# A change to a kernel

A Trainium2 kernel in raw Bass. Each change is traced through the code before it is run; then its result is given, and at the end why.

## The inputs

From the reference program:

~~~python
D_MODEL = 1024
BATCH = 1
SEQ = 256
DEPTH = 1
CHUNK = 64
N_ATTN_HEADS = 8
HEAD_DIM = 64
D_ATTN = N_ATTN_HEADS * HEAD_DIM
D_LRU = D_MODEL - D_ATTN
N_LRU_BLOCKS = 8
LRU_BLOCK = D_LRU // N_LRU_BLOCKS
CONV_WIDTH = 4
LRU_C = 8.0
N_IDX_HEADS = 8
IDX_DIM = 64
TOPK_MAX = 256
Q_BLOCK = 128
NUM_BUCKETS = 32
MAX_DISTANCE = 128
D_FF = 2816
N_MOD = 9
EPS = 1e-6
SPLIT_SIZES = (D_ATTN, D_ATTN, D_ATTN, N_IDX_HEADS * IDX_DIM, IDX_DIM, N_IDX_HEADS, D_LRU, D_LRU)
D_IN = sum(SPLIT_SIZES)
DEPTH_2 = 2
GRID_W = 64
CTX_LEN = 256
N_MIXERS = 3
ROPE_THETA = 10000.0
NEG_INF = -1e30
MLA_V = 64
MLA_HEADS = D_MODEL // MLA_V
MLA_NOPE = 64
MLA_ROPE = 32
MLA_QK = MLA_NOPE + MLA_ROPE
MLA_Q_LORA = 12 * MLA_V
MLA_KV_LORA = 4 * MLA_V
DIFF_HD = 64
DIFF_HEADS = D_MODEL // (2 * DIFF_HD)
DIFF_WIDTH = DIFF_HEADS * 2 * DIFF_HD
SWA_HD = 64
SWA_HEADS = D_MODEL // SWA_HD
SWA_KV_HEADS = 4
SWA_GROUP = SWA_HEADS // SWA_KV_HEADS
WINDOW = 128
PEER_HEADS = 8
PEER_KEYS = 128
def setup_inputs(seed=0):
    out = dict(first_inputs(seed))
    for name, value in second_inputs(seed + 1).items():
        if name != "x":
            out[name + "_2"] = value
    return out
def setup_inputs(seed=0):
    import zlib
    import numpy as np
    out = dict(_drawn_inputs(seed))
    spreads = {}
    factors = {'lru_conv_b': 3.784,
     'lru_b_a': 8.0,
     'lru_b_i': 8.0,
     'ffn2_post_g': 3.282,
     'norm_mix_2': 8.0,
     'norm_ffn_2': 4.815,
     'mla_g_cq_2': 8.0,
     'mla_g_ckv_2': 8.0,
     'mla_g_q_2': 8.0,
     'mla_g_k_2': 8.0,
     'diff_g_q_2': 8.0,
     'diff_g_k_2': 8.0,
     'diff_g_sub_2': 8.0}
    for name, (base, spread) in spreads.items():
        noise = np.random.default_rng([zlib.crc32(name.encode()), seed]).standard_normal(out[name].shape)
        drawn = base * np.exp(spread * noise) if base else spread * noise
        out[name] = jnp.asarray(drawn.astype(out[name].dtype))
    for name, factor in factors.items():
        out[name] = (out[name] * factor).astype(out[name].dtype)
    return out
~~~

## The kernel

This version passes the check below. Parts that the changes do not touch are left out, as marked.

~~~python
from contextlib import ExitStack
import itertools
import numpy as np
import concourse.bass as bass
from concourse import mybir
F32 = mybir.dt.float32
F32R = mybir.dt.float32r
U32 = mybir.dt.uint32
I32 = mybir.dt.int32
ALU = mybir.AluOpType
ACT = mybir.ActivationFunctionType
AX = mybir.AxisListType
P = 128
# ... lines 14 to 26 left out
MLA_NOPE = 64
# ... lines 28 to 76 left out
    at, out = 0, {}
# ... lines 78 to 83 left out
class Signal:
    def __init__(self, sem, base):
        self.sem, self.base = sem, base
    def at(self, n):
        return n + self.base
class Chain:
    def __init__(self, eng, counted):
        self.eng, self.counted, self.n = eng, counted, 0
# ... lines 92 to 95 left out
class Core:
    def __init__(self, nc, ctx, io):
# ... lines 98 to 111 left out
        self.ones = sb("ones", [P, P])
# ... lines 113 to 133 left out
        self.ps = ctx.enter_context(nc.psum_tensor("ps", [P, 8, 512], F32))
# ... lines 135 to 156 left out
        at, width = COL_AT[name]
# ... lines 158 to 160 left out
        at, width = ROW_AT[name]
# ... lines 162 to 190 left out
def first(f, n):
    return isinstance(f, int) and f < n
def one(i):
    return bass.ds(i, 1) if not isinstance(i, int) else slice(i, i + 1)
PARTS = ((0, 0), (0, 1), (1, 0))
PARTS_BY_TOKENS = ((0, 0), (1, 0), (0, 1))
class SplitWeights:
    def __init__(self, k, g, n, at, bufs=2):
        self.k, self.g, self.n, self.bufs = k, g, n, bufs
        self.ahead = 0
        self.w = k.split_room(at, bufs, 2, TILES * P)
        self.highs = k.count_of("weights_high", n)
        self.used = k.count_of("weights_used", n)
    def skipped(self, c, early):
        return isinstance(c, int) and (c >= self.n or c < self.ahead and not early)
# ... lines 206 to 272 left out
class Setup(Stage):
    def __init__(self, k, side, lam):
        self.k, self.s, self.silu, self.lam = k, k.stage(), side.silu, lam
        self.cols_load = k.count_of("cols_load", 16)
        self.load = k.count_of("small_loads", 16)
        self.cond_high = k.count_of("cond_high", 1)
        self.cond_low = k.count_of("cond_low", 1)
        self.pair = k.count_of("pair_sum_ready", 1)
        self.x_load = k.x_load = k.count_of("x_loads", 16)
        self.late = k.late_load = k.count_of("late_loads", 16 * 3)
# ... lines 283 to 305 left out
    def gpsimd(self, pool):
        k = self.k
        pool.memset(k.eps[:], EPS)
        pool.memset(k.ones[:], 1.0).then_inc(k.ones_ready.sem, 1)
class Modulation(Stage):
    def __init__(self, k, setup):
        self.k, self.s, self.setup = k, k.stage(), setup
        self.rows_done = MOD_HEAD // 2
        self.copied = k.count_of("mod_rows_copied", self.rows_done)
        self.turned = k.count_of("mod_turned", self.rows_done)
        self.added = k.count_of("mod_added", self.rows_done)
        self.row = k.room(0, 2, 512)
        self.w = SplitWeights(k, FIRST["mod1"], MOD_HEAD, 6144, bufs=4)
    def scalar(self, act):
# ... lines 320 to 330 left out
        late = k.late_load
        act.dma_start(k.xT[:, :, SEQ:BOTH], io["ctxT"]).then_inc(late.sem, 16)
        act.dma_start(k.w_rope[:], io["w_rope"]).then_inc(late.sem, 16)
# ... lines 334 to 337 left out
        def turn(j):
            pe.wait_ge(self.copied.sem, self.copied.at(j + 1))
            if j == 0:
                pe.wait_ge(pair.sem, pair.at(1))
            if j >= 2:
                pe.wait_ge(self.added.sem, self.added.at(j - 1))
            for q in range(4):
                mm = pe.matmul(k.ps[:, 2 + j % 2, q:q + 1], self.row[0:2, j % 2, q * P:(q + 1) * P],
                               k.pair_sum[0:2, 0:1], start=True, stop=True)
            mm.then_inc(self.turned.sem, 1)
# ... lines 348 to 379 left out
class SideModulation:
    FIRST_BLOCK, MLA_FIRST, MLA_LATER, SECOND = range(4)
    def __init__(self, k):
# ... lines 383 to 396 left out
        self.steps = k.count_of("side_steps", sum(DT * len(c) for g in self.groups for _, _, c in g))
        self.work, self.totals = [], []
        n_tiles, n_steps = 0, 0
        for g, group in enumerate(self.groups):
            work, totals = [], []
            for layer, m, conds in group:
                mine = list(range(len(totals), len(totals) + len(conds)))
                totals += [[layer, m, cond, 0] for cond in conds]
# ... lines 405 to 415 left out
    def load(self, pool, g):
        for _ in self.loads(pool, g):
            pass
    def loads(self, pool, g):
        buffers = self.buffers[g]
        for i, (n, _) in enumerate(self.work[g]):
# ... lines 422 to 428 left out
    def begin(self, dve, g):
        def steps():
            for i, (n, ops) in enumerate(self.work[g]):
                w = self.buffers[g][i % 4]
                dve.wait_ge(self.loaded[i % 4].sem, self.loaded[i % 4].at(16 * (n // 4 + 1)))
                for total, cond, t, before, after in ops:
# ... lines 435 to 438 left out
                    else:
                        dve.wait_ge(self.steps.sem, self.steps.at(before))
# ... lines 441 to 443 left out
        self.todo, self.total = steps(), sum(len(ops) for _, ops in self.work[g])
# ... lines 445 to 449 left out
    def gains(self, dve, blocks=(), layer=None):
        k = self.k
        kinds = (("ffn1_pre", "ffn1_post", 0.5), ("mix_pre", "mix_post", 1.0), ("ffn2_pre", "ffn2_post", 0.5))
        for b, which in blocks:
            pre, post, half = kinds[b]
            at = (3 * b + 1) * DT
            if which == 0:
                dve.scalar_tensor_tensor(k.coef[:, b, 0, :], k.mod1[:, at:at + DT], 1.0, k.col(pre), ALU.add, ALU.mult)
            else:
                dve.scalar_tensor_tensor(k.coef[:, b, 1, :], k.mod1[:, at + DT:at + 2 * DT], half, k.col(post),
                                         ALU.mult, ALU.mult)
        if layer is not None:
            l, kind = layer
            name = ("norm_mix", "norm_ffn")[kind]
            for s in range(1 if (l, kind) == (1, 1) else 2):
# ... lines 465 to 473 stand in the diff
        self.added = side.k.count_of("side_added", 1)
        self.gained = side.k.count_of("side_gained", 1)
    def tensor(self, pe):
        side, k = self.side, self.side.k
        for n, i in enumerate(self.which):
            pe.wait_ge(side.steps.sem, side.steps.at(side.totals[self.g][i][3]))
            total = side.sums[self.g][i]
# ... lines 481 to 488 stand in the diff
        for n, i in enumerate(self.which):
            layer, m, cond, _ = side.totals[self.g][i]
            at = slice(m * DT, (m + 1) * DT)
            if layer is None:
                out, bias = k.mod1[:, at], k.col("b_ada", m * DT, DT)
            else:
                out, bias = k.mod2[:, layer, at, cond - 1], k.col("b_ada2", N_MOD2 * layer + m * DT, DT)
            turned = k.ps[:, self.bank, self.column + n * DT:self.column + (n + 1) * DT]
# ... lines 497 to 499 left out
        side.gains(dve, self.blocks, self.layer)
# ... lines 501 to 506 left out
class Norm(Stage):
    source = None
    split_before = False
    def __init__(self, k, parts, high=None, before=None, after=None, sq=None, late=None):
        self.late = late
        self.sq = k.hT if sq is None else sq
        self.k, self.s, self.parts, self.high, self.before, self.after = k, k.stage(), parts, high, before, after
        self.highs = k.count_of("norm_highs", DT * len(parts)) if high is not None else None
        self.lo, self.hi = parts[0][0], parts[-1][1]
        self.squares = k.count_of("norm_squares", DT)
        self.sums = k.count_of("norm_sums", 1)
        self.root = k.count_of("norm_root", 1)
        self.inverse = k.count_of("norm_inverse", 1)
        self.scaled = k.count_of("norm_scaled", DT * len(parts))
        self.written = k.count_of("norm_written", DT * len(parts) - 1)
# ... lines 522 to 526 left out
    def scalar(self, act):
        k, w = self.k, slice(self.lo, self.hi)
        for t in range(DT):
            self.source.wait_x(act, t)
# ... lines 531 to 535 left out
        for turn in (self.before, self.late):
# ... lines 537 to 539 left out
        for t in range(DT):
            for lo, hi, _, shift in self.parts:
                n += 1
                act.wait_ge(self.scaled.sem, self.scaled.at(n))
                out = k.hT if self.high is None else self.high
                last = act.activation(out[:, t, lo:hi], k.hT[:, t, lo:hi], ACT.Identity, bias=shift[:, t:t + 1])
                if self.high is not None:
                    last.then_inc(self.highs.sem, 1)
                else:
                    last.then_inc(self.written.sem if n < DT * len(self.parts) else k.stage_done, 1)
    def tensor(self, pe):
        k, w = self.k, slice(self.lo, self.hi)
        for t in range(DT):
# ... lines 553 to 558 stand in the diff
    def vector(self, dve):
        k = self.k
        k.enter(dve, self.s)
        T = self.hi - self.lo
        if self.following and not self.split_before:
            self.following.early_lows(dve)
        elif self.split_before and isinstance(self.source, PostNorm):
            self.following.low(dve, 1, 1, early=True)
        if self.before:
            self.before.vector(dve)
# ... lines 569 to 571 left out
        if self.late:
            self.late.vector(dve)
        def low(t):
            for p, (lo, hi, _, shift) in enumerate(self.parts):
# ... lines 576 to 580 left out
        for t in range(DT):
            for lo, hi, gain, _ in self.parts:
# ... lines 583 to 589 left out
        if self.after:
            self.after.vector(dve)
class PostNorm(Stage):
    ahead = source = None
    def __init__(self, k, gain, at, before, after=None):
        self.k, self.s, self.gain, self.before, self.after = k, k.stage(), gain, before, after
        self.y = k.ps[:, 2:6, :].rearrange("p b (two t) -> p (b two) t", two=2)
        self.sq = k.room(at, DT, SEQ)
        self.squares = k.count_of("norm_squares", DT)
        self.sums = k.count_of("norm_sums", 1)
        self.root = k.count_of("norm_root", 1)
        self.inverse = k.count_of("norm_inverse", 1)
        self.scaled = k.count_of("post_scaled", DT)
        self.x_ready = k.count_of("x_ready", DT - 1)
# ... lines 604 to 608 left out
    def scalar(self, act):
        k = self.k
        self.source.wait_output(act)
# ... lines 612 to 617 left out
            self.ahead.high(act, 1, 1, early=True)
    def tensor(self, pe):
        k = self.k
        if self.before:
            self.before.tensor(pe)
        for t in range(DT):
            pe.wait_ge(self.squares.sem, self.squares.at(t + 1))
            mm = pe.matmul(k.ps[:, 0, 0:SEQ], k.ones[:], self.sq[:, t, :], start=t == 0, stop=t == DT - 1)
# ... lines 626 to 631 stand in the diff
        if self.before:
            self.before.vector(dve)
        if self.ahead:
            self.ahead.low(dve, 0, 0, early=True)
        dve.wait_ge(self.root.sem, self.root.at(1))
        dve.reciprocal(k.rstd[:, 0:SEQ], k.root[:, 0:SEQ]).then_inc(self.inverse.sem, 1)
        dve.wait_ge(self.inverse.sem, self.inverse.at(1))
        def add(t):
# ... lines 640 to 648 left out
class FeedForward(Stage):
    BANKS = (0, 1, 6, 7)
    def __init__(self, k, name, h, side, group):
        self.k, self.s, self.h, self.side, self.group = k, k.stage(), h, side, group
        self.w = SplitWeights(k, FIRST[name + "_up"], FT + FT // 2, 0)
        self.act = k.split_room(8192 + 2048, 2, FT, SEQ)
        at = 10240 + 2 * FT * SEQ
        self.silu = k.room(at, 2, SEQ)
        self.raw = k.room(at + 2 * SEQ, 2, SEQ)
        self.silu_ready = k.count_of("ffn_silu", FT)
        self.hidden = k.count_of("ffn_hidden", FT)
        self.high = k.count_of("ffn_hidden_high", FT)
        self.low = k.count_of("ffn_hidden_low", FT)
# ... lines 662 to 748 left out
class Projections(Stage):
    ORDER = (7, 8, 6, 4, 5, 9, 10, 0, 1, 2, 3)
    CHUNKS = len(ORDER)
    def __init__(self, k, h, index, lru):
        self.k, self.s, self.h, self.index, self.lru = k, k.stage(), h, index, lru
        self.w = SplitWeights(k, FIRST["w_in"], self.CHUNKS + 2, k.mix.scratch)
        self.proj, self.v = k.mix.proj, k.mix.v
        self.copied = k.count_of("proj_copied", self.CHUNKS + 1)
    def wait_bank(self, pe):
        pe.wait_ge(self.lru.acts.sem, self.lru.acts.at(2))
    def tensor(self, pe):
        k, w = self.k, self.w
        early_products(pe, self.ready, w, self.h, lambda c, j: k.ps[:, c, j * SEQ:(j + 1) * SEQ], shared=True)
        for c in range(EARLY, self.CHUNKS):
# ... lines 763 to 772 left out
            if 4 <= c < 8:
# ... lines 774 to 776 left out
                self.index.products(pe, c - 4)
            elif c == 8:
# ... lines 779 to 790 left out
    def scalar(self, act):
# ... lines 792 to 794 left out
        act.wait_ge(self.ready.after.turned.sem, self.ready.after.turned.at(1))
        act.dma_start(k.lru_w[:], k.io["lru_w"]).then_inc(k.late_load.sem, 16)
        for c in range(self.CHUNKS):
# ... lines 798 to 803 left out
            elif 4 <= c < 8:
                self.index.relus_of(act, c - 4)
            elif c == 8:
                self.lru.sigmoids(act, 0)
            elif c == 9:
                self.lru.sigmoids(act, 1)
            elif c == 10:
# ... lines 811 to 814 left out
    def vector(self, dve):
# ... lines 816 to 819 left out
        for c in range(EARLY, self.CHUNKS + 2):
# ... lines 821 to 824 left out
            elif c == 5:
                lru.softplus(dve)
            elif 6 <= c < 10:
# ... lines 828 to 830 left out
            elif c == 10:
                index.best_of(dve, 0, 2, 6)
            elif c == 11:
                index.best_of(dve, 0, 6, 8)
                index.best_of(dve, 1, 0, 2)
            elif c == 12:
# ... lines 837 to 842 left out
class MixRoom:
    def __init__(self, k):
        self.proj = k.room(0, 22, SEQ)
        self.v = k.room(5632, 2, 512)
        self.mergedT = k.room(6656, DT, SEQ)
        self.scratch = 8704
        self.bias = k.room(18944, 2, HEADS1, SEQ)
        self.xl, self.ki, self.wi, self.qi, self.gl, self.q, self.kk = 0, 4, 5, 6, 10, 14, 18
class Recurrence:
    def __init__(self, k):
        self.k = k
        m, at = k.mix, 23040
        names = ("xc", "r", "i", "a", "b", "h", "gelu", "sq")
        self.t = {n: k.room(at + 1024 * j, 4, SEQ) for j, n in enumerate(names)}
        self.xl, self.gl = m.proj[:, m.xl:m.xl + 4, :], m.proj[:, m.gl:m.gl + 4, :]
        self.dve_chain = k.count_of("lru_dve_chain", 200)
        self.conv = k.count_of("lru_conv", 1)
        self.gates = k.count_of("lru_gates", 1)
        self.steps = k.count_of("lru_steps", 10)
        self.acts = k.count_of("lru_acts", 10)
        self.sums = k.count_of("lru_sums", 1)
        self.sp = k.small[:, 16:64].rearrange("p (a b) -> p a b", b=4)
# ... lines 865 to 938 left out
    def vector(self, dve, step):
# ... lines 940 to 943 left out
        elif step == 1:
            dve.scalar_tensor_tensor(t["b"], t["sq"], 1.0, t["b"], ALU.add, ALU.mult).then_inc(self.steps.sem, 1)
        elif step == 6:
            dve.wait_ge(self.acts.sem, self.acts.at(5))
            chain(dve.tensor_tensor(t["b"], t["b"], t["i"], ALU.mult))
        elif 7 <= step < 11:
# ... lines 950 to 953 left out
        elif step == 11:
            dve.tensor_tensor(t["h"], t["h"], t["gelu"], ALU.mult).then_inc(self.steps.sem, 1)
    def scalar(self, act, u):
# ... lines 957 to 960 left out
        elif u == 14:
            act.wait_ge(self.steps.sem, self.steps.at(4))
            act.activation(t["sq"], t["h"], ACT.Square).then_inc(self.acts.sem, 1)
    def tensor(self, pe):
        k, t = self.k, self.t
        pe.wait_ge(self.acts.sem, self.acts.at(6))
        for c in range(4):
            mm = pe.matmul(k.ps[:, 7, 0:SEQ], k.ones[:], t["sq"][:, c, :], start=c == 0, stop=c == 3)
# ... lines 969 to 981 left out
class Indexer:
    def __init__(self, k):
        self.k = k
        at = 6656
        self.score = k.room(at, 2, SEQ)
        self.best = k.room(at + 512, 2, 8)
        self.wi = k.room(at + 528, 2, HEADS1)
        self.relu = k.room(at + 1024, 4, SEQ)
        self.turned = k.count_of("index_weights_turned", 1)
        self.scores = k.count_of("index_scores", 16)
        self.relus = k.count_of("index_relus", 16)
        self.added = k.count_of("index_added", 17)
        self.dve_chain = k.count_of("index_dve_chain", 100)
    def place(self, u):
        return u // 4 % 2, u % 4 + u // 8 * 4
    def turn(self, pe):
        k, m = self.k, self.k.mix
        for q in range(2):
            mm = pe.transpose(k.ps[:, 2, q * 8:q * 8 + 8], m.proj[0:8, m.wi, q * P:(q + 1) * P], k.ident[0:8, 0:8])
        mm.then_inc(self.turned.sem, 1)
    def products(self, pe, group):
# ... lines 1003 to 1036 left out
    def best_of(self, dve, q, lo, hi):
# ... lines 1038 to 1044 left out
        for _ in range(lo, hi):
# ... lines 1046 to 1055 left out
class Unit:
    def __init__(self, q, keys, values, out, bias=None, weight=None, head=None, scale=None):
        self.scale = scale
        self.q, self.keys, self.values, self.out = q, keys, values, out
        self.bias, self.weight, self.head = bias, weight, head
        self.n = 128 * len(values)
        self.width = values[0].shape[-1]
class Attention(Stage):
    def __init__(self, k, units, at, scale=None, turn=None, turned=None, beside=None, side=None, paired=False):
        self.paired = paired
        self.beside, self.side = beside, side
        self.k, self.s, self.units, self.scale, self.turn, self.buf = k, k.stage(), units, scale, turn, turned
# ... lines 1068 to 1093 left out
    def bank(self, u):
# ... lines 1095 to 1115 left out
    def tensor(self, pe):
        k, units = self.k, self.units
        self.source.wait_bank(pe)
# ... lines 1119 to 1121 left out
        def score(u, n):
# ... lines 1123 to 1129 left out
            for i in range(u, u + n):
                x = units[i]
                pe.matmul(k.ps[:, self.bank(i), 0:x.n], x.q, x.keys, start=True, stop=True).then_inc(self.scores.sem, 1)
        def turn(u):
            x = units[u]
            pe.wait_ge(self.exps.sem, self.exps.at(u + 1))
            if u >= 2:
                pe.wait_ge(self.copies.sem, self.copies.at(u - 1))
            for j in range(x.n // P):
                mm = pe.transpose(k.ps[:, 2 + u % 2, j * P:(j + 1) * P], self.probs[:, u % 2, j * P:(j + 1) * P], k.ident)
            mm.then_inc(self.turns.sem, 1)
# ... lines 1141 to 1153 left out
        for step in range(-3, n):
            if step + 3 < n:
# ... lines 1156 to 1159 left out
                elif step % 2:
# ... lines 1161 to 1167 left out
    def scalar(self, act):
# ... lines 1169 to 1176 left out
        for u, x in enumerate(self.units):
# ... lines 1178 to 1182 left out
            src = k.ps[:, self.bank(u), 0:x.n] if x.bias is None else self.logits[:, u % 3, :]
# ... lines 1184 to 1190 left out
    def vector(self, dve):
# ... lines 1192 to 1196 left out
        def row_max(u):
# ... lines 1198 to 1201 left out
            src = k.ps[:, self.bank(u), 0:x.n]
# ... lines 1203 to 1254 left out
class TurnNormed(Stage):
    def __init__(self, k, lru):
        self.k, self.s, self.lru = k, k.stage(), lru
        self.moved = k.count_of("turn_moved", 1)
        self.sq = k.room(k.mix.scratch, 2, 512)
        self.ms, self.root, self.inv = (k.small[:, a:a + 2] for a in (90, 92, 94))
        self.squares = k.count_of("turn_squares", 3)
        self.scaled = k.count_of("turn_scaled", 3)
        self.turned = k.count_of("turn_turned", 1)
    def scalar(self, act):
        k, m = self.k, self.k.mix
        k.enter(act, self.s)
        for q in range(2):
            act.activation(self.sq[:, q, :], m.attn[:, q, :], ACT.Square,
                           accum_out=self.ms[:, q:q + 1]).then_inc(self.squares.sem, 1)
        act.wait_ge(self.squares.sem, self.squares.at(2))
        act.activation(self.root, self.ms, ACT.Sqrt, bias=k.eps[:, 0:1], scale=1.0 / 512).then_inc(self.squares.sem, 1)
# ... lines 1272 to 1295 left out
class OutProduct(Stage):
    def __init__(self, k, name, a):
        self.k, self.s, self.g, self.a = k, k.stage(), FIRST[name], a
# ... lines 1299 to 1315 left out
class Store(Stage):
    def __init__(self, k, columns=SEQ):
        self.k, self.s, self.columns = k, k.stage(), columns
        self.stored = k.count_of("output_stored", 16)
# ... lines 1320 to 1324 left out
class TokenProduct(Stage):
    def __init__(self, k, name, n_k, tiles, lhs, out, at=None, norm=None, steps={}, norm_rows={}, chain=None):
        self.norm, self.steps, self.norm_rows = norm, steps, norm_rows
        self.chain = chain or (norm and norm.chain)
        self.k, self.s, self.g, self.n_k, self.tiles = k, k.stage(), FIRST[name], n_k, tiles
        self.lhs, self.out, self.chunks = lhs, out, dict(CHUNKS)[name]
        self.w = SplitWeights(k, self.g, self.chunks, at) if at is not None else None
        self.even = [sum(t % 2 == 0 for ts in tiles[:n + 1] for t in ts) for n in range(len(tiles))]
        self.odd = [sum(t % 2 for ts in tiles[:n + 1] for t in ts) for n in range(len(tiles))]
        self.act_copied = k.count_of("rows_act_copied", self.even[-1])
        self.dve_copied = k.count_of("rows_dve_copied", self.odd[-1])
# ... lines 1336 to 1342 left out
        for at, (n, t) in enumerate(quads):
# ... lines 1344 to 1395 left out
    def vector(self, dve):
        self.k.enter(dve, self.s)
        chain = Chain(dve, self.chain) if self.norm else None
        def step(c):
            for name, j in self.steps.get(c, ((), ()))[1]:
                if name == "prepare":
                    self.norm.prepare(dve, chain)
                elif name == "sums":
                    self.norm.sums(dve, chain, j)
                elif name == "scale":
# ... lines 1406 to 1411 left out
class Latent(Stage):
    def __init__(self, k, latent, rope, side, gate):
        self.gate = gate
        self.k, self.s, self.g, self.side = k, k.stage(), FIRST["mla_down"], side
        self.latent, self.rope = latent, rope
        self.products = k.count_of("mla_rope_products", 1)
        self.copied = k.count_of("mla_latent_copied", 5)
    def tensor(self, pe):
# ... lines 1420 to 1434 left out
        mm.then_inc(self.products.sem, 1)
# ... lines 1436 to 1445 left out
    def scalar(self, act):
# ... lines 1447 to 1454 left out
        act.wait_ge(self.products.sem, self.products.at(1))
# ... lines 1456 to 1473 left out
class LatentNorm(Stage):
    def __init__(self, k, latent, sq, high, low):
        self.k, self.s, self.latent, self.sq, self.high, self.low = k, k.stage(), latent, sq, high, low
        self.normed = k.count_of("latent_normed", DT)
        self.highs = k.count_of("latent_highs", 6)
        self.parts = ((0, 6, "g_cq"), (6, 8, "g_ckv"))
        self.squares = k.count_of("norm_squares", DT)
        self.sums = k.count_of("norm_sums", 2)
        self.root = k.count_of("norm_root", 2)
        self.inverse = k.count_of("norm_inverse", 2)
        self.roots = (k.root, k.rstd)
        self.written = k.count_of("latent_written", 6)
# ... lines 1486 to 1491 left out
    def scalar(self, act):
        k = self.k
        for j, (lo, hi, _) in enumerate(self.parts):
            act.wait_ge(self.sums.sem, self.sums.at(j + 1))
            act.activation(self.roots[j][:], k.ps[:, j, :], ACT.Sqrt, bias=k.eps[:, 0:1],
                           scale=1.0 / (P * (hi - lo))).then_inc(self.root.sem, 1)
        for t in range(6):
            act.wait_ge(self.normed.sem, self.normed.at(t + 1))
            act.activation(self.high[:, t, :], self.latent[:, t, :], ACT.Copy).then_inc(self.highs.sem, 1)
    def tensor(self, pe):
        k = self.k
        for j, (lo, hi, _) in enumerate(self.parts):
            for t in range(lo, hi):
# ... lines 1505 to 1510 stand in the diff
        self.following.early_lows(dve)
        def low(t):
            dve.wait_ge(self.highs.sem, self.highs.at(t + 1))
            dve.tensor_tensor(self.low[:, t, :], self.latent[:, t, :], self.high[:, t, :].bitcast(F32), ALU.subtract)\
               .then_inc(self.written.sem, 1)
        for j, (lo, hi, gain) in enumerate(self.parts):
            dve.wait_ge(self.root.sem, self.root.at(j + 1))
            dve.reciprocal(self.roots[j][:], self.roots[j][:]).then_inc(self.inverse.sem, 1)
# ... lines 1519 to 1527 left out
class HeadNorm(Stage):
    def __init__(self, k, jobs, tmp_at, inside=None, side=None):
        self.k, self.jobs, self.tmp_at, self.side = k, jobs, tmp_at, side
        self.s = None if inside else k.stage()
        self.squared = k.count_of("head_squares", len(jobs))
        self.summed = k.count_of("head_summed", len(jobs))
        self.rooted = k.count_of("head_roots", len(jobs))
        self.chain = k.count_of(f"head_chain{inside or self.s}", 60)
        self.stats = []
        for j, (x, *_) in enumerate(jobs):
            n = x.shape[1] * x.shape[2]
            self.stats.append(k.small[:, 96 + 64 * j:96 + 64 * j + n])
    def tmp(self, j):
        _, tiles, heads, d = self.jobs[j][0].shape
# ... lines 1542 to 1552 left out
    def scale(self, dve, chain, j):
        x, gain, factor, _ = self.jobs[j]
        _, tiles, heads, d = x.shape
# ... lines 1556 to 1564 left out
    def rotate(self, dve, chain, j):
        x, _, _, (cos, sin, nf) = self.jobs[j]
        _, tiles, heads, d = x.shape
# ... lines 1568 to 1596 left out
class LatentHeads:
    GROUPS = ((0, 5), (5, 10), (10, 16))
    def __init__(self, k, q, keys, rope, tables, rooms, keys_room):
        self.k, self.q, self.keys, self.rope, self.tables = k, q, keys, rope, tables
        self.rooms, self.keys_tmp = rooms, k.room(keys_room, 4, MLA_HEADS, MLA_NOPE)
        self.free = k.hT[:].rearrange("p t n -> p (t n)")
        stats = k.small[:, 96:224]
        self.both = stats
        self.q_stat, self.k_stat = (stats[:, 64 * i:64 * i + 64].rearrange("p (t h) -> p t h", t=4) for i in range(2))
        self.gain = k.small[:, 288:384]
        self.rope_sum = k.small[:, 384:388]
        self.squared = k.count_of("latent_squares", 4)
        self.summed = k.count_of("latent_summed", 4)
        self.rooted = k.count_of("latent_roots", 2)
        self.chains = [k.count_of(f"latent_chain_{name}", 60) for name in ("q", "kv")]
# ... lines 1612 to 1626 left out
    def squares(self, act, j):
        source, out = (self.keys[:, :, :, 0:MLA_NOPE], self.keys_tmp) if j == 3 else self.group(j)[:2]
        act.activation(out, source, ACT.Square).then_inc(self.squared.sem, 1)
    def sums(self, dve, chain, j):
        dve.wait_ge(self.squared.sem, self.squared.at(j + 1))
        source, out = (self.keys_tmp, self.k_stat) if j == 3 else self.group(j)[1:]
        if j < 3:
            dve.tensor_reduce(out, source, AX.X, ALU.add).then_inc(self.summed.sem, 1)
            return
        chain(dve.tensor_reduce(out, source, AX.X, ALU.add))
# ... lines 1637 to 1640 left out
        at = 64 * (j - 2)
# ... lines 1642 to 1674 left out
class TurnTokens(Stage):
    def __init__(self, k, a, high, low):
        self.k, self.s, self.a, self.high, self.low = k, k.stage(), a, high, low
        self.turned = k.count_of("tokens_turned", DT)
        self.highs = k.count_of("turn_highs", DT)
        self.lows = k.count_of("turn_lows", DT - 1)
# ... lines 1681 to 1712 left out
class GatedProduct(Stage):
    def __init__(self, k, name, a, at, parts, side=None):
        self.k, self.s, self.a, self.parts, self.side = k, k.stage(), a, parts, side
        self.w = SplitWeights(k, FIRST[name], 4, at)
        self.x_ready = k.count_of("x_ready", DT - 1)
# ... lines 1718 to 1723 left out
    def tensor(self, pe):
        k, w = self.k, self.w
        T = self.a[0].shape[2]
# ... lines 1727 to 1757 left out
class DiffLambda:
    def __init__(self, k):
        self.k = k
        self.chained = k.count_of("lambda_chain", 2)
        self.exps = k.count_of("lambda_exps", 1)
        self.tmp = k.small[:, 256:384]
        self.sums = k.small[:, 384:386]
# ... lines 1765 to 1776 left out
def mla_stages(k, side, mla_gate, peer_gain):
# ... lines 1778 to 1788 left out
    stages += [
# ... lines 1790 to 1797 left out
        TokenProduct(k, "mla_ukv", 2, [four] * 4, lambda _, t, r: latent[:, 6 + t, tile(r)], kv_out,
# ... lines 1799 to 1813 left out
    stages.append(Attention(k, units, 20480, turn=heads, turned=turned, side=peer_gain))
# ... lines 1815 to 1846 left out
    stages.append(Attention(k, units, 18432, turn=heads, turned=turned, paired=True))
# ... lines 1848 to 1852 left out
class PeerQuery(Stage):
    def __init__(self, k, l, T, h, queries):
        self.k, self.s, self.T, self.h, self.q = k, k.stage(), T, h, queries
        self.w = SplitWeights(k, FIRST[f"peer{l}_q"], 8, 16384)
        self.l, self.kept = l, k.count_of("x_kept", 16)
        self.copied = k.count_of("peer_q_copied", 8)
# ... lines 1859 to 1892 left out
class PeerScores(Stage):
    def __init__(self, k, l, n, high, queries, scores):
        self.k, self.s, self.g, self.n, self.q, self.scores = k, k.stage(), FIRST[f"peer{l}_keys"], n, queries, scores
        self.products = k.count_of("peer_scores", n)
        self.copied = k.count_of("peer_scores_copied", n)
        self.high, self.moved = high, k.count_of("peer_high_moved", 1)
    def tensor(self, pe):
# ... lines 1900 to 1902 left out
        for j in range(self.n):
# ... lines 1904 to 1908 left out
            mm.then_inc(self.products.sem, 1)
    def scalar(self, act):
# ... lines 1911 to 1914 left out
        for j in range(self.n):
            act.wait_ge(self.products.sem, self.products.at(j + 1))
# ... lines 1917 to 1941 left out
class PeerTable(Stage):
    def __init__(self, k, l, T, half):
        self.k, self.s, self.l, self.T = k, k.stage(), l, T
        self.g, self.pairs = FIRST[f"peer{l}_{half}"], P // 2
        self.acts, self.gates = k.acts_dram[l], k.gates_dram[l]
        self.from_token = 0 if l else GATHERED
# ... lines 1948 to 1952 left out
    def next_load(self, sp, c, f, load):
        if not isinstance(c, int) or self.g + c + RING < N_RING:
            load(c + (self.g + RING), (self.g + f) % RING)
class GatheredHidden:
    def __init__(self, k, hidden):
# ... lines 1958 to 1974 left out
        self.buffer, self.before, last, uses = [], [], {}, {}
        for s in range(PAIRS):
            b = s % 5 if s < routing else (s - routing + routing % 5) % 7
            self.buffer.append(b)
            self.before.append(last.get(b))
# ... lines 1980 to 2000 left out
    def gpsimd(self, pool, pair):
        rows = self.k.io["u_rows"]
        while self.issued < PAIRS:
            s = self.issued
            before, b = self.before[s], self.buffer[s]
            ready = 8 if before is None else self.pair_of[before] + 1
# ... lines 2007 to 2010 left out
            if before is not None:
                pool.wait_ge(self.dotted.sem, self.dotted.at(before + 1))
            elif b >= 5:
# ... lines 2014 to 2052 left out
class PeerHidden(PeerTable):
    def __init__(self, k, l, T, scores, at):
        super().__init__(k, l, T, "u")
# ... lines 2056 to 2072 left out
        at = iter(np.cumsum([at + n * HC * P, 256, 256, 256, 2048, 128, 128, 128, 128, 128, 128, 2048, 512, 512, 512]).tolist())
        self.v, self.i = (k.room(next(at), HC, PEER_TOPK) for _ in range(2))
        next(at)
        self.sums = k.room(next(at), PEER_HEADS, PEER_TOPK * PEER_TOPK)
        self.sv, self.si, self.ia, self.ib, self.fa, self.fb = (k.room(next(at), PEER_HEADS, PEER_TOPK) for _ in range(6))
# ... lines 2078 to 2082 left out
        self.routes = [k.room(next(at), n, PAIRS) for _ in range(3)]
# ... lines 2084 to 2103 left out
        self.products = k.count_of("gate_products", lots)
# ... lines 2105 to 2108 left out
    def walk(self, eng, body, between=None, lots=None, after=None):
# ... lines 2110 to 2119 left out
        if after:
            after()
        if body:
            walk(eng, self.lots_to, self.pairs, 4, body)
    def sync(self, sp, load):
        k = self.k
        def body(c, f, i, step, halves=(0, 1)):
# ... lines 2127 to 2134 left out
            if isinstance(c, int) and c == self.pairs - 4:
                self.values.first_loads(sp)
        def piece(n, b):
# ... lines 2138 to 2140 left out
            sp.dma_start(self.gates[:, groups, b, :],
                         self.block[:, b % 2, rows, :].rearrange("column (group row) t -> column group (row t)", row=each))\
# ... lines 2143 to 2153 left out
        def after():
            for n in range(each, PIECES):
                piece(n, self.T // self.tokens - 1)
        self.walk(sp, body, lots=lots, after=after)
    def scalar(self, act):
# ... lines 2159 to 2164 left out
        def body(c, f, i, step, halves=(0, 1)):
            for j in halves:
# ... lines 2167 to 2174 left out
                if not isinstance(c, int) or c + 2 < self.pairs:
                    high(j, f + 2, i, step)
            if isinstance(c, int) and c == self.pairs - 2:
                self.values.high(act, 0, 0, 0, 4)
            if isinstance(c, int) and c == self.route_pairs - 2:
                act.wait_ge(self.shifted.sem, self.shifted.at(1))
                act.activation(self.routes[2], self.routes[2], ACT.Exp).then_inc(self.exps.sem, 1)
        def lots(c, f, i, step, halves=(0, 1)):
            u = c - self.route_pairs
            b = u // self.block_pairs
            for q in halves:
                act.wait_ge(self.products.sem, self.products.at(2 * u + q + 1))
# ... lines 2187 to 2214 left out
    def tensor(self, pe):
# ... lines 2216 to 2234 left out
        def turn():
            pe.wait_ge(self.cut.sem, self.cut.at(1))
            for route, out in zip(self.route_parts, self.parts):
                for j in range(self.T // P):
                    mm = pe.transpose(out[:, j * P:(j + 1) * P], route[:, j, :], self.ident_half)
            mm.then_inc(self.turns.sem, 1)
        def lots(c, f, i, step, halves=(0, 1)):
            for q in halves:
# ... lines 2243 to 2250 left out
                mm.then_inc(self.products.sem, 1)
# ... lines 2252 to 2296 left out
    def vector(self, dve):
# ... lines 2298 to 2323 left out
        def lots(c, f, i, step):
            for q in range(2):
                if not first(c, self.route_pairs + 1):
                    dve.wait_ge(self.products.sem, c * 2 + self.products.at(q - 1 - 2 * self.route_pairs))
# ... lines 2328 to 2338 left out
                if gather:
                    for _ in range(1 + q):
# ... lines 2341 to 2351 left out
class GatheredValues:
    def __init__(self, k, values, hidden):
        self.k, self.hidden = k, hidden
        rooms = [15872 + D * i for i in range(3)] + [23552, 24576]
        self.buffers = [k.room(at, D) for at in rooms]
        self.n = len(rooms)
        self.total = k.hT[:, 0:4, SEQ:BOTH]
        self.rows = k.io["weights"].rearrange("k p (two n) -> (k p two) n", two=2)
        self.first = FIRST_CHUNK["peer0_v"] * P * 2 * D
        self.landed = [k.count_of(f"v_row_landed{b}", 16 * len(range(b, PAIRS, self.n))) for b in range(self.n)]
        self.added = k.count_of("rows_added", PAIRS)
        self.issued = self.taken = 0
# ... lines 2364 to 2385 left out
class PeerValues(PeerTable):
    def __init__(self, k, l, T, hidden, side=None):
        super().__init__(k, l, T, "v")
        self.side = side
# ... lines 2390 to 2405 left out
        self.products = k.count_of("peer_v_products", n)
# ... lines 2407 to 2421 left out
    def high(self, act, c, f, i, step):
        k = self.k
        self.wait_loaded(act, f, i, step)
        if not first(c, 2):
            act.wait_ge(self.products.sem, c + self.products.at(-1))
# ... lines 2427 to 2430 left out
    def sync(self, sp, load):
# ... lines 2432 to 2434 left out
        def body(c, f, i, step):
            self.next_load(sp, c, f, load)
            if not isinstance(c, int) or c + 2 < self.pairs:
                sp.wait_ge(self.w_low.sem, c + self.w_low.at(1))
                self.pair_loads(sp, c + 2, f)
            if f % pairs_of == pairs_of - 1 and (not isinstance(c, int) or c + 2 * pairs_of < self.pairs):
# ... lines 2441 to 2451 left out
    def vector(self, dve):
# ... lines 2453 to 2467 left out
        self.finish(dve, (self.back, 16), (self.products, self.pairs))
# ... lines 2469 to 2485 left out
    def gpsimd(self, pool):
        if self.side:
            self.k.enter(pool, self.s)
            work, loads = self.side.work[self.side.SECOND], self.side.loads(pool, self.side.SECOND)
            ends = np.cumsum([len(ops) for _, ops in work]).tolist()
# ... lines 2491 to 2496 left out
    def tensor(self, pe):
# ... lines 2498 to 2502 left out
        def body(c, f, i, step):
            pe.wait_ge(k.chunk_products, c + (self.g + 1))
            pe.wait_ge(self.w_low.sem, c + self.w_low.at(1))
            if self.l:
# ... lines 2507 to 2514 left out
                mm.then_inc(self.products.sem, 1)
# ... lines 2516 to 2522 left out
            mm.then_inc(self.products.sem, 1)
        walk(pe, 0, self.pairs, 4, body)
class PeerAdd(Stage):
    def __init__(self, k, parts, gathered):
        self.k, self.s, self.parts = k, k.stage(), parts
        self.gathered, self.turned = gathered, k.count_of("gathered_turned", 1)
        self.x_ready = k.count_of("x_ready", DT - 1)
# ... lines 2530 to 2549 left out
class PeerAddTurned(Stage):
    def __init__(self, k, gate, at):
        self.k, self.s, self.gate = k, k.stage(), gate
        self.rows = k.room(at, 2, D)
        self.act_copied = k.count_of("peer_rows_act", 2)
        self.dve_copied = k.count_of("peer_rows_dve", 2)
        self.turned = k.count_of("peer_rows_turned", DT)
# ... lines 2557 to 2581 left out
def peer_stages(k, l, side=None, gate=None):
    T = BOTH if l == 0 else SEQ
# ... lines 2584 to 2589 left out
    before = [Norm(k, [p[:4] for p in parts], high, after=gate), PeerQuery(k, l, T, (high, k.hT_split[:, :, 0:T]), queries),
# ... lines 2591 to 2593 left out
    return before + [
            hidden, values,
            PeerAddTurned(k, parts[0][4], 0) if l else PeerAdd(k, [(a, b, g) for a, b, _, _, g in parts], values.gather)]
# ... lines 2597 to 2619 left out
def program(nc, io):
    with ExitStack() as ctx:
        k = Core(nc, ctx, io)
        k.mix = MixRoom(k)
        k.bias_ready = k.count_of("bias_ready", 16)
        k.ones_ready = k.count_of("ones_ready", 1)
        side = SideModulation(k)
        turn = lambda g, ms, bank, **more: SideTurn(side, g, ms, bank, **more)
        shift = lambda j: k.mod1[:, j * DT:(j + 1) * DT]
        h = lambda at: (k.split_room(at, DT, SEQ), k.hT_split[:, :, 0:SEQ])
        h_ffn, h_mix = h(8192), h(k.mix.scratch + 8192)
        h_diff = (k.split_room(18432, DT, BOTH), k.hT_split)
        after = 18944
# ... lines 2633 to 2645 stand in the diff
        stages = [
            setup,
            Modulation(k, setup),
            Norm(k, [(0, SEQ, k.coef[:, 0, 0, :], shift(0))], h_ffn[0]),
            FeedForward(k, "ffn1", h_ffn, side, side.FIRST_BLOCK),
            PostNorm(k, k.coef[:, 0, 1, :], after, ffn1_post, mix_gain),
            Norm(k, [(0, SEQ, k.coef[:, 1, 0, :], shift(3))], h_mix[0], mix_gain, post_gains),
            Projections(k, h_mix, Indexer(k), lru),
            mix_attention(k, lru, ffn2_gain),
# ... lines 2655 to 2659 left out
            PostNorm(k, k.coef[:, 2, 1, :], after, None, mla_gain),
        ]
        for l in range(2):
            stages.append(Norm(k, [(0, SEQ, k.coef2[:, l, 0, 0, :], k.mod2[:, l, 0:DT, 0]),
                                   (SEQ, BOTH, k.coef2[:, l, 0, 1, :], k.mod2[:, l, 0:DT, 1])],
                               h_diff[0] if l else None, None if l else mla_gain, None,
                               k.room(0, DT, BOTH), second_gain if l else mla_shift))
            stages += mla_stages(k, side, mla_gate, peer_gain) if l == 0 else diff_stages(k, h_diff, second_rest)
            stages += peer_stages(k, l, None if l else side, None if l else peer_gate)
        stages[0].split_ahead(stages[1].w, 4)
        stages[2].source = setup
        for stage, following in zip(stages, stages[1:]):
            if isinstance(following, Norm) and isinstance(stage, (PostNorm, GatedProduct, PeerAdd)):
                following.source = stage
            if isinstance(following, (PostNorm, Attention)):
                following.source = stage
            if isinstance(stage, LatentNorm):
                stages[stages.index(stage) - 1].later = stage
        for stage, following in zip(stages[1:], stages[2:]):
            if isinstance(stage, (Norm, LatentNorm, TurnTokens)) and following.w:
                stage.tiles_to(following)
            elif isinstance(stage, Norm):
                following.ready = stage
        for stage, following in zip(stages, stages[1:]):
            if isinstance(following, Norm) and isinstance(stage, (PostNorm, GatedProduct)) and following.following:
                stage.ahead, following.split_before = following.following, True
        stages.append(Store(k))
        with nc.Block() as block:
            @block.sync
            def _(sp):
                mixer = FIRST["w_in"]
                def load(c, slot):
                    if not first(c, RING):
                        sp.wait_ge(k.chunk_products, c - (RING - 1))
                    if isinstance(c, int) and mixer <= c < mixer + Projections.CHUNKS:
                        at = mixer + Projections.ORDER[c - mixer] + SKIPPED
                    else:
                        at = c if isinstance(c, int) and c < MOD_HEAD else c + SKIPPED
# ... lines 2698 to 2703 left out
                for stage in stages:
                    if isinstance(stage, (PeerHidden, PeerValues)):
# ... lines 2706 to 2710 left out
            def _(pool):
# ... lines 2712 to 2714 left out
            def _(act):
# ... lines 2716 to 2718 left out
            def _(dve):
# ... lines 2720 to 2722 left out
            def _(pe):
# ... lines 2724 to 2756 left out
def _columns(a):
# ... lines 2758 to 2768 left out
    return np.ascontiguousarray(np.concatenate([parts[n] for n, _ in COLS], 1))
# ... lines 2770 to 2772 left out
    both = np.stack([pos // 64, pos % 64], 1).astype(np.float32)
# ... lines 2774 to 2776 left out
def _rows(a):
# ... lines 2778 to 2788 left out
    return np.ascontiguousarray(np.concatenate([parts[n] for n, _ in ROWS], 1))
# ... lines 2790 to 2812 left out
def kernel(**inputs):
# ... lines 2814 to 2818 left out
    io = {n: nc.dram_tensor(f"in_{n}", v.shape, F32, kind="ExternalInput").ap() for n, v in arrays.items()}
    io["out"] = nc.dram_tensor("out", (P, DT, SEQ), F32, kind="ExternalOutput").ap()
# ... lines 2821 to 2824 left out
~~~

## The check

Each version is built for the chip and then run in the instruction-level simulator with its race detector on. The run must end, and the outputs must be finite and agree with the reference within bounds. A version can fail by a data race, a semaphore race, a deadlock, NaN or inf, wrong values, a read of memory that it has not written, or a refusal by the build. The simulator fills memory that was never written with NaN and refuses most reads of bytes that still belong to an earlier tile.

## Change 1, to the kernel above

~~~diff
--- before.py
+++ after.py
@@ -465,9 +465,13 @@
                 at = (3 * kind + 1) * DT
                 dve.scalar_tensor_tensor(k.coef2[:, l, kind, s, :], k.mod2[:, l, at:at + DT, s], 1.0,
                                          k.col(name, 8 * l, 8), ALU.add, ALU.mult)
+def keep_busy(k, pe, bank, products):
+    for _ in range(products):
+        pe.matmul(k.ps[:, bank, 3 * P:4 * P], k.ones[:], k.ones[:], start=True, stop=True)
 class SideTurn:
-    def __init__(self, side, g, ms, bank, blocks=(), layer=None, column=0):
+    def __init__(self, side, g, ms, bank, blocks=(), layer=None, column=0, busy=0):
         self.side, self.g, self.bank, self.blocks, self.layer = side, g, bank, blocks, layer
+        self.busy = busy
         self.column = column
         self.which = [i for i, (_, m, _, _) in enumerate(side.totals[g]) if m in ms]
         self.turned = side.k.count_of("side_turned", 1)
@@ -481,8 +485,9 @@
             for q in range(DT):
                 tile = total[:, q * P:(q + 1) * P] if len(total.shape) == 2 else total[:, q // 2, q % 2 * P:(q % 2 + 1) * P]
                 at = self.column + n * DT + q
-                mm = pe.matmul(k.ps[:, self.bank, at:at + 1], tile, k.ones[:, 0:1], start=True, stop=True)
+                mm = pe.matmul(k.ps[:, self.bank, at:at + P], tile, k.ones[:], start=True, stop=True)
         mm.then_inc(self.turned.sem, 1)
+        keep_busy(k, pe, self.bank, self.busy)
     def vector(self, dve):
         side, k = self.side, self.side.k
         dve.wait_ge(self.turned.sem, self.turned.at(1))
@@ -553,6 +558,8 @@
             pe.wait_ge(self.squares.sem, self.squares.at(t + 1))
             mm = pe.matmul(k.ps[:, 0, 0:self.hi - self.lo], k.ones[:], self.sq[:, t, w], start=t == 0, stop=t == DT - 1)
         mm.then_inc(self.sums.sem, 1)
+        if not (self.late or self.after):
+            keep_busy(k, pe, 0, 32)
         for turn in (self.late, self.after):
             if turn:
                 turn.tensor(pe)
@@ -626,6 +633,8 @@
         mm.then_inc(self.sums.sem, 1)
         if self.after:
             self.after.tensor(pe)
+        elif not self.before:
+            keep_busy(k, pe, 0, 44)
     def vector(self, dve):
         k = self.k
         k.enter(dve, self.s)
@@ -1505,6 +1514,7 @@
                 pe.wait_ge(self.squares.sem, self.squares.at(t + 1))
                 mm = pe.matmul(k.ps[:, j, :], k.ones[:], self.sq[:, t, :], start=t == lo, stop=t == hi - 1)
             mm.then_inc(self.sums.sem, 1)
+        keep_busy(k, pe, 2, 36)
     def vector(self, dve):
         k = self.k
         k.enter(dve, self.s)
@@ -2633,13 +2643,13 @@
         ffn1_post = turn(0, (2,), 7, blocks=[(0, 1)])
         mix_gain = turn(0, (3, 4), 6, blocks=[(1, 0)])
         post_gains = turn(0, (5, 8), 7, blocks=[(1, 1), (2, 1)])
-        ffn2_gain = turn(0, (6, 7), 6, blocks=[(2, 0)])
+        ffn2_gain = turn(0, (6, 7), 6, blocks=[(2, 0)], busy=28)
         mla_gain = turn(1, (1,), 6, layer=(0, 0))
-        mla_shift = turn(1, (0,), 7)
+        mla_shift = turn(1, (0,), 7, busy=16)
         mla_gate = turn(1, (2,), 6)
         peer_gain = turn(2, (3, 4), 2, layer=(0, 1))
-        peer_gate = turn(2, (5,), 7)
-        second_gain = turn(3, (0, 1), 1, layer=(1, 0))
+        peer_gate = turn(2, (5,), 7, busy=32)
+        second_gain = turn(3, (0, 1), 1, layer=(1, 0), busy=20)
         second_rest = turn(3, (2, 3, 4, 5), 7, layer=(1, 1), column=SEQ)
         lru = Recurrence(k)
         setup = Setup(k, side, DiffLambda(k))
~~~

### Trace

1. The hunks, in order.
- New `keep_busy(k, pe, bank, products)`: `products` matmuls of `k.ones[:]` by `k.ones[:]` into `k.ps[:, bank, 384:512]`, each `start=True, stop=True`, with no wait and no increment. `SideTurn` gains `busy`.
- `SideTurn.tensor`: the output widens from `at:at + 1` to `at:at + P`, the moving operand from `k.ones[:, 0:1]` to `k.ones[:]`; `keep_busy` on `self.bank` follows the increment of `turned`.
- `Norm.tensor`: 32 filler matmuls into bank 0 after the increment of `sums`, when neither `late` nor `after` is set.
- `PostNorm.tensor`: 44 fillers into bank 0 after `sums`, when neither `after` nor `before` is set.
- `LatentNorm.tensor`: 36 fillers into bank 2 after both `sums` increments.
- `program`: `busy` is 28 (`ffn2_gain`, bank 6), 16 (`mla_shift`, bank 7), 32 (`peer_gate`, bank 7), 20 (`second_gain`, bank 1).

2. Operands. `k.ones` is `[P, P]` in SBUF, so K = 128, M = 128, N = 128. The output is 128 fp32 columns of `ps`, shape `[P, 8, 512]`, inside one bank. Columns 384 to 511 are bytes 1536 to 2047 of that bank. `k.ones` is written by `pool.memset(k.ones[:], 1.0).then_inc(k.ones_ready.sem, 1)`. Each filler follows a matmul in the same method that already reads `k.ones`, so its first read on TensorE is not new; the wait on `ones_ready` is left out. The operands are legal.

3. The widened turn, values. DT is 8 (D_MODEL 1024 over P 128, matching `k.col(name, 8 * l, 8)`). With column 0 and n = 0: q = 0 writes columns 0 to 127, all holding the column sums of tile 0. q = 1 overwrites 1 to 128 with those of tile 1, and q = 7 writes 7 to 134. The Trainium skill, TensorE: Matmul & The Clock Gate, states that matmuls start and end in program order. Column `at` is therefore last written by its own matmul, since later ones start higher. With `start=True` each overwrites. The read `k.ps[:, self.bank, self.column + n * DT:self.column + (n + 1) * DT]` sees the same values as before.

4. The widened turn, bounds. The widest case is `second_rest`, `column=SEQ` = 256, four values of m. With two conditions each, `which` has at most 8 entries, so `at` reaches 256 + 7·8 + 7 = 319 and the slice ends at 447, below 512. The column-0 turns end far lower. Does the wider write cover live data of another stage in the same bank? `second_rest` starts at 256 and only grows upward, leaving 0 to 255 untouched. For `peer_gain` in bank 2 and the turns in banks 6 and 7, the neighbouring uses of those columns are in lines left out.

5. `Norm` fillers: which norms take them? `stages[2]` is `Norm(k, [(0, SEQ, ...)], h_ffn[0])`, with `before`, `after` and `late` all None, so `not (self.late or self.after)` holds. The mix norm has `after=post_gains` and is skipped. The two loop norms have `late` set and are skipped. In `peer_stages`, `after=gate` is `peer_gate` for l = 0 (skipped) and None for l = 1 (taken, T = 256). The first site met is `stages[2]`.

6. `stages[2]` by hand. For t = 0 to 7 TensorE waits `squares >= t + 1` and accumulates into `k.ps[:, 0, 0:256]`. The t = 7 matmul carries `mm.then_inc(self.sums.sem, 1)`. The next 32 TensorE instructions write `k.ps[:, 0, 384:512]` on all 128 partitions with no wait. Do they spoil the sum? Their `start=True` clears written-bits of bank 0 but no data, the group is already closed, and columns 0 to 255 are not written. The values stand.

7. Who reads that sum, and when? The lines of `Norm.scalar` that take the root are left out. The printed lines still fix the purpose. `sums` counts 1 and is raised by the last matmul of the sum in bank 0, `root` counts 1, and the sum exists only in PSUM. TensorE has no PSUM read port, so another engine must read bank 0 once `sums` reaches 1. The sibling `LatentNorm.scalar` prints the form: `act.wait_ge(self.sums.sem, ...)` then `act.activation(self.roots[j][:], k.ps[:, j, :], ACT.Sqrt, ...)`.

8. Is that read ordered against the fillers? The increment of `sums` releases the reader at the moment filler 1 may start. The reader cannot wait for the fillers, because none of them increments anything, and any later TensorE increment belongs to products that need the normalised output. The fillers cannot wait for the reader, because `keep_busy` holds no `wait_ge` and none stands between it and the `then_inc`. The bytes are disjoint: 0 to 1023 read, 1536 to 2047 written. The Trainium skill, PSUM — Partial Sum Buffer, states that a TensorE write and a ScalarE or VectorE read in the same bank and quadrant collide even on disjoint columns, and that guarding must be by bank. Both accesses span all four quadrants of bank 0. At 56 to 107 ns each, 32 fillers last about 1.8 to 3.4 µs, covering the root activation. This is an unordered bank conflict.

9. `SideTurn` fillers, fully printed. For `ffn2_gain`: `mm.then_inc(self.turned.sem, 1)`, then 28 writes to `k.ps[:, 6, 384:512]`. VectorE does `dve.wait_ge(self.turned.sem, self.turned.at(1))` and forms `turned = k.ps[:, self.bank, ...]` in the same bank 6, low columns. The wait on `turned` does not link those reads to the fillers. The same holds for `mla_shift` and `peer_gate` in bank 7 and `second_gain` in bank 1. These last three are more conflicts of the same kind, met later.

10. `PostNorm` fillers. The printed instances have `before=ffn1_post` or `after=mla_gain` and skip them. An instance in lines 2655 to 2659 is left out; one with neither would repeat step 8 on bank 0.

11. `LatentNorm` fillers. The sums sit in banks 0 and 1 (`k.ps[:, j, :]`, j = 0, 1) and the fillers in bank 2, so the two `Sqrt` reads are in other banks. Earlier readers of bank 2 in `Latent` are left out.

12. Semaphores. No increment or wait is added or moved, so every `count_of` total is unchanged and no wait cycle arises.

13. Weighing. Shapes and bounds are legal, the values read are unchanged (steps 3 and 6), and no count moves. The missing order between the fillers and the reader of the same bank holds on every schedule, first on bank 0 in `stages[2]`, then at the turns `mla_shift`, `peer_gate` and `second_gain`. The forecast is a data race in the form of a PSUM bank conflict, most likely reported at the first norm.

Verdict before the run: it fails with a data race (chance of passing: 14 in 100).

### Result

The version failed with a data race.

~~~text
PsumBankConflict: PSUM bank conflict (core 0): Activation READ(ps) and the earlier PE WRITE(ps) both use PSUM bank 0, partitions 0-31, and nothing orders them: the earlier instruction is PE instruction #98 and engine Activation is only synchronized with PE instructions through #88.
Prior Instruction I-12763 :  PE Matmult out=[dt.float32@ps_set+384:[[4096, 128], [1, 128]]] in=[dt.float32@ones_set:[[128, 128], [1, 128]], dt.float32@ones_set:[[128, 128], [1, 128]]] start_tensor_calc=True stop_tensor_calc=True tile_size=(128, 128) tile_position=(0, 0) 
Current Instruction I-3344 : ACT Activation wait:S[norm_sums]>=1 out=[dt.float32@root_set:[[512, 128], [1, 256]]] in=[dt.float32@ps_set:[[4096, 128], [1, 256]], dt.float32@eps_set:[[1, 128], [1, 1]], 0.0009765625, 0] func=ActivationFunctionType.Sqrt  update:S[norm_root]++1
~~~

## Trying a fix

Steps 8 and 9 found it: PE #98 is one of `stages[2]`'s 32 fillers at `ps_set+384`, while Activation, released by `norm_sums` through PE #88, reads bank 0. Fillers can follow that read, by a wait on `root`, or in the turns precede the increment of `turned`.

~~~diff
--- before.py
+++ after.py
@@ -482,4 +482,6 @@
         for n, i in enumerate(self.which):
             pe.wait_ge(side.steps.sem, side.steps.at(side.totals[self.g][i][3]))
+            if n == 0:
+                keep_busy(k, pe, self.bank, self.busy)
             total = side.sums[self.g][i]
             for q in range(DT):
@@ -488,5 +490,4 @@
                 mm = pe.matmul(k.ps[:, self.bank, at:at + P], tile, k.ones[:], start=True, stop=True)
         mm.then_inc(self.turned.sem, 1)
-        keep_busy(k, pe, self.bank, self.busy)
     def vector(self, dve):
         side, k = self.side, self.side.k
@@ -560,4 +561,5 @@
         mm.then_inc(self.sums.sem, 1)
         if not (self.late or self.after):
+            pe.wait_ge(self.root.sem, self.root.at(1))
             keep_busy(k, pe, 0, 32)
         for turn in (self.late, self.after):
@@ -635,4 +637,5 @@
             self.after.tensor(pe)
         elif not self.before:
+            pe.wait_ge(self.root.sem, self.root.at(1))
             keep_busy(k, pe, 0, 44)
     def vector(self, dve):
~~~

The `root` wait puts the bank 0 fillers after the square root's read. In `SideTurn` the fillers come after the first `steps` wait, where the turn already writes that bank, and `turned` now covers them. No total changes, and, of the signals that the same TensorE method sends, `root` needs only sums already signalled. Remaining risks rest on left-out lines: an earlier reader of bank 2 in `Latent`, or live columns that the widened turns or fillers overwrite. A pass is more likely than not. Chance of passing: 73 in 100.

The patched version passed the check.

The pass shows that the simulator accepts the waits and the new order, though not on a chip; no hunk was tested alone. The patch cures the fault. It gives up fillers during the root read and after `turned`, which now comes behind the fillers. The cause's naming of `stages[2]` and the forecast's "`root` needs only sums already signalled" rest on left-out lines, as does the order of earlier bank 2 readers against the `LatentNorm` fillers.

## Why change 1 failed

The rule is in the Trainium skill, PSUM — Partial Sum Buffer: a TensorE write and a ScalarE or VectorE read or write in one bank and quadrant must be ordered, even on disjoint columns. In the original kernel the matmul that incremented `sums` or `turned` was the last one its method wrote to that bank before the reader ran, so the reader's wait covered every write.

A chip was not run. Where the two accesses overlap in time, the skill reports `PSUM_COLLISION`, status 1004, and mostly wrong data for the colliding reader.

The trace in hindsight. Step 8 decided it. Step 7 inferred the root read from left-out lines, and the message confirms it. Step 8's remark on later TensorE increments also rested on left-out lines. Its 56 to 107 ns per filler is the skill's figure for bf16 matmuls, while the message shows `dt.float32` operands, so the 1.8 to 3.4 µs is unsupported; the verdict does not need it.

Step 9's "fully printed" is false: the instruction that consumes `turned` is left out. Its conflicts were not reached in the failing run, and the patched version orders those fillers before the increment of `turned`.

Step 4's two conditions were a guess. The widened turn and the `LatentNorm` fillers in bank 2 stand unchanged in the patched version, which passed; this settles steps 4 and 11 for the simulator only.

To carry over. When filler matmuls are added after the matmul that increments a semaphore, check which bank and quadrants the released ScalarE or VectorE instruction reads or writes. Different columns of the same bank and quadrant do not separate them; another bank or quadrant, a wait for that instruction, or fillers placed before the increment does.
